# A change to a kernel

A Trainium2 kernel in raw Bass. Each change is traced through the code before it is run; then its result is given, and at the end why.

## The inputs

From the reference program:

~~~python
D_MODEL = 1024
BATCH = 1
SEQ = 512
DEPTH = 2
F32 = jnp.float32
N_BRANCH = 4
ROPE_THETA = 500000.0
NORM_EPS = 1e-6
Q_BLOCK = 128
NEG_INF = -1e30
GDN_HEADS = 4
GDN_DK = 64
GDN_DV = 64
GDN_CONV = 4
GDN_CHUNK = 64
MLA_HEADS = 4
MLA_Q_LORA = 256
MLA_KV_LORA = 128
MLA_NOPE = 64
MLA_ROPE = 32
MLA_DV = 64
RWKV_HEADS = 4
RWKV_DH = 64
RWKV_DECAY_LORA = 64
RWKV_AAA_LORA = 64
RWKV_GATE_LORA = 128
RWKV_GN_EPS = 64e-5
DSA_HEADS = 4
DSA_DH = 64
IDX_HEADS = 8
IDX_DH = 64
IDX_TOPK_MAX = 256
D_FF = 4 * D_MODEL
GDN_QKV = 2 * GDN_HEADS * GDN_DK + GDN_HEADS * GDN_DV
GDN_SPLITS = (GDN_QKV, GDN_HEADS, GDN_HEADS, GDN_HEADS * GDN_DV)
MLA_SPLITS = (MLA_Q_LORA, MLA_KV_LORA, MLA_ROPE)
RWKV_W = RWKV_HEADS * RWKV_DH
RWKV_SPLITS = (RWKV_W, RWKV_W, RWKV_W, RWKV_DECAY_LORA, RWKV_AAA_LORA, RWKV_GATE_LORA)
DSA_W = DSA_HEADS * DSA_DH
DSA_SPLITS = (IDX_HEADS * IDX_DH, IDX_DH, IDX_HEADS, DSA_W, DSA_W, DSA_W)
GATE_SPLITS = (D_MODEL,) * N_BRANCH
~~~

The reference program's inputs, by name, type and shape:

~~~text
x: float32 [1, 512, 1024]
positions: int32 [1, 512]
mix_norm_g: float32 [2, 1024]
w_in: float32 [2, 1024, 7920]
gdn_conv_w: float32 [2, 4, 768]
gdn_a_log: float32 [2, 4]
gdn_dt_bias: float32 [2, 4]
gdn_norm_g: float32 [2, 64]
mla_q_norm_g: float32 [2, 256]
mla_kv_norm_g: float32 [2, 128]
mla_w_uq: float32 [2, 256, 384]
mla_w_ukv: float32 [2, 128, 512]
rwkv_mu: float32 [2, 1024]
rwkv_w0: float32 [2, 256]
rwkv_w_w2: float32 [2, 64, 256]
rwkv_a0: float32 [2, 256]
rwkv_w_a2: float32 [2, 64, 256]
rwkv_w_g2: float32 [2, 128, 256]
rwkv_k_k: float32 [2, 256]
rwkv_k_a: float32 [2, 256]
rwkv_r_k: float32 [2, 4, 64]
rwkv_ln_w: float32 [2, 256]
rwkv_ln_b: float32 [2, 256]
w_out_gdn: float32 [2, 256, 1024]
w_out_mla: float32 [2, 256, 1024]
w_out_rwkv: float32 [2, 256, 1024]
w_out_dsa: float32 [2, 256, 1024]
w_o: float32 [2, 1024, 1024]
mlp_norm_g: float32 [2, 1024]
w_up: float32 [2, 1024, 4096]
w_down: float32 [2, 4096, 1024]
final_norm_g: float32 [1024]
~~~

## The kernel

This version passes the check below. Parts that the changes do not touch are left out, as marked.

~~~python
from contextlib import ExitStack
from itertools import chain
import numpy as np
import concourse.bass as bass
from concourse import mybir
ALU = mybir.AluOpType
ACT = mybir.ActivationFunctionType
F32 = mybir.dt.float32
F32R = mybir.dt.float32r
I32 = mybir.dt.int32
AX_X = mybir.AxisListType.X
P = 128
T = 512
D = 1024
L = 2
KT = D // P
TT = T // P
C = 64
NC = T // C
H = 4
M = TT * H
# ... lines 22 to 30 left out
LEVELS = (8, 16, 32)
BLOCK = 8
# ... lines 33 to 62 left out
def _constants():
# ... lines 64 to 73 left out
    half = lambda a: np.asarray(a, np.float32)[np.arange(P) % C, :C]
# ... lines 75 to 113 left out
    at, cols = 0, []
# ... lines 115 to 119 left out
    return np.ascontiguousarray(np.concatenate(cols, axis=1))
# ... lines 121 to 130 left out
def build(nc, x_in, pos_in, wstream, par_in, const_in, tabs, x_dram, out):
    ctx = ExitStack()
    with ctx:
# ... lines 134 to 158 left out
        with nc.sbuf_tensor("arena", [P, AQ * T], F32) as arena:
            pass
        parts = sb("parts", [P, 4, KT, T], F32R)
        def ar(q, shape, at=0):
            n = int(np.prod(shape))
            v = arena[:, q * T + at:q * T + at + n]
            if len(shape) == 1:
                return v
            names = " ".join("abcd"[:len(shape)])
            return v.rearrange(f"p ({names}) -> p {names}", **{k: s for k, s in zip("abcd", shape)})
        xT = ar(AQ - KT, (KT, T))
        def cst(name):
            a, w = CONST[name]
            return consts[:, a:a + w]
# ... lines 173 to 178 left out
        S, per, before, key = {}, {}, {}, {}
# ... lines 180 to 189 left out
        a_full = sem("a_full")
        f_full = sem("f_full")
        v_full = sem("v_full")
# ... lines 193 to 208 left out
        for name, n in (
            ("split_hi", NU), ("split_lo", NU),
            ("n_sq", 16), ("n_acc", 14), ("n_var", 2), ("n_rec", 1), ("n_rs", 1), ("n_g", 8), ("n_hi", 16), ("n_h", 16),
# ... lines 212 to 218 stand in the diff
            ("g_l2s", 1), ("g_qk", 1), ("g_t1", 1), ("g_sp", 1), ("g_t2", 1), ("g_g", 2), ("g_feat", 6), ("g_gc", 1),
            ("g_row", 2), ("g_d", 2), ("g_prep", 1),
# ... lines 221 to 233 left out
        def at(l, name, k):
            return l * per[key[name]] + before[name] + k
# ... lines 236 to 241 left out
            def next(self, pool, done, value=None):
                i = self.used[pool] % len(self.pools[pool])
                self.used[pool] += 1
                sem_, emptied = self.reader[pool][i]
                if value is None:
                    self.counts[key[done]] = self.counts.get(key[done], 0) + 1
                    value = self.counts[key[done]]
                self.reader[pool][i] = (S[done], value)
                return self.pools[pool][i], sem_, emptied
# ... lines 251 to 253 left out
            def next(self):
                self.n += 1
                return self.n
            def bank(self):
                return self.banks[(self.n - 1) % len(self.banks)]
        def compact(V, i):
            n = M * BLOCK
            return V["y"].rearrange("p m c -> p (m c)")[:, i * n:(i + 1) * n].rearrange("p (m c) -> p m c", c=BLOCK)
        def of_parity(view, hp):
            return view.rearrange("p (k x) c -> p k x c", x=2)[:, :, hp, :]
        def quarter(i):
            return slice(i * C, (i + 1) * C)
# ... lines 266 to 268 left out
        R = dict(
            rw=ar(0, (4, T + 1)), rm=ar(9, (8, T)), sw=ar(5, (2, T)), cs=ar(7, (2, T)), a=ar(35, (2, T)), g=ar(29, (2, T)),
            p=ar(17, (2, T)), pi=ar(19, (2, T)), pe=ar(21, (2, T)), kk=ar(23, (2, T)), tmp=ar(25, (2, T)),
            rt=ar(27, (2, T)), et=ar(0, (2, T)), bd=ar(31, (2, T)), kd=ar(33, (2, T)),
            bh=ar(39, (2, T)), kh=ar(41, (2, T)), bon=ar(43, (2, T)),
# ... lines 274 to 280 stand in the diff
            ci=mg[:, 0:6, :], zi=mg[:, 4:6, :], co=ar(31, (6, T)), z=ar(13, (2, T)), sig=ar(37, (6, T)), sq=ar(0, (4, T)), rs=ar(37, (4, T)),
            egc=ar(15, (2, T)), ers=ar(17, (2, T)), beta=ar(19, (2, T)), kb=ar(0, (2, T)), rt=ar(2, (2, T)), et=ar(4, (2, T)),
            bh=ar(21, (2, T)), vb=ar(23, (2, T)), d=ar(7, (M, C)), u=ar(37, (M, C)), arb=ar(39, (M, C)),
            e_tok=ar(15, (TT, 256)), v_tok=ar(19, (TT, 256)), b_tok=ar(17, (TT, 256)),
            x=ar(25, (M, C)), y=ar(27, (M, C)), t=ar(29, (M, C)),
            wt=ar(0, (2, T)), up=ar(4, (TT, 256)), o=ar(7, (2, T)), sq2=ar(9, (2, T)),
            g_wide=ar(41, (M * C,)), b_wide=ar(43, (M * C,)),
# ... lines 288 to 314 left out
        def _(sp):
            sp.dma_start(consts[:, 0:2 * P], const_in[:, 0:2 * P]).then_inc(const_here, 16)
            for half in range(2):
                cols = slice(half * D // 2, (half + 1) * D // 2)
                sp.dma_start(xin[:, :, cols], x_in.rearrange("(t p) d -> p t d", p=P)[:, :, cols]).then_inc(x_here[half], 16)
# ... lines 320 to 348 left out
        def _(pool):
            pool.dma_start(par[:], par_in[0]).then_inc(par_here, 16)
            for g in range(L * NU):
                l, u = divmod(g, NU)
                pool.wait_ge(S["split_hi"], g + 1)
                for half in range(2):
                    ks = slice(4 * half, 4 * half + 4)
                    raw = ring[:, g % RING, ks, :]
                    ins = nc.gpsimd.tensor_tensor(w_lo[:, g % SPLIT, ks, :], raw, w_hi[:, g % SPLIT, ks, :].bitcast(F32), ALU.subtract)
# ... lines 358 to 374 left out
        def _(pe):
# ... lines 376 to 384 left out
            def split_product(g, b, hi, lo, sem_name=None, k0=0, between=None):
                s = g % SPLIT
                for k in range(KT):
                    if sem_name:
# ... lines 389 to 396 stand in the diff
                return ins
            def feat_group(want, l, hi, lo, pool, done, sem_name=None, k0=0):
# ... lines 399 to 402 left out
            def mean_square(l):
# ... lines 404 to 406 left out
                mm(b[:], cst("ones"), sums[1], start=True, stop=True).then_inc(v_full, 1)
# ... lines 408 to 421 left out
            def gate(l, br, m, between=None):
                g = begin_unit(("merge", br, m), l)
                b, reader, emptied = banks.next("a", "mg_sig")
                pe.wait_ge(reader, emptied)
                split_product(g, b, h_hi, h_lo, between=between).then_inc(a_full, 1)
                return merges_to(g)
            def gates(l, br, i):
                return [gate(l, br, 2 * i), gate(l, br, 2 * i + 1)]
            def merge(l, br, slot, i, output=None):
                numbers = gates(l, br, i)
# ... lines 432 to 490 left out
            def pair_matrices(lhs, rhs, x):
                b0, reader, emptied = banks.next("v", x + "_mat")
                pe.wait_ge(reader, emptied)
                b1, reader, emptied = banks.next("v", x + "_mat")
                pe.wait_ge(reader, emptied)
                for k in range(TT * 2):
                    t, f = divmod(k, 2)
                    for p_ in range(2):
                        cols = quarter(2 * t + p_)
                        last0 = mm(b0[quarter(p_), k * C:(k + 1) * C], lhs[0:C, f, cols], rhs[0:C, f, cols], start=True, stop=True)
                        last1 = mm(b1[quarter(p_), k * C:(k + 1) * C], lhs[C:P, f, cols], rhs[C:P, f, cols], start=True, stop=True)
                last0.then_inc(v_full, 1)
                last1.then_inc(v_full, 1)
            def chunk_products(pool, done, half, lhs, rhs):
                b, reader, emptied = banks.next(pool, done)
                pe.wait_ge(reader, emptied)
                for k in range(M // 2):
                    m = half * M // 2 + k
                    for p_ in range(2):
                        ins = mm(b[quarter(p_), k * C:(k + 1) * C], lhs[quarter(p_), m, :], rhs(m, p_), start=True, stop=True)
                ins.then_inc(v_full if pool == "v" else a_full, 1)
            def spread_rows(l, x, V):
                b, reader, emptied = banks.next("v", x + "_e")
                pe.wait_ge(reader, emptied)
                pe.wait_ge(S[x + "_uc"], at(l, x + "_uc", 1))
                uc, at_ = compact(V, 0), 0
                for k in range(BLOCK - 1):
                    n = M * (BLOCK - 1 - k)
# ... lines 519 to 560 stand in the diff
                for c in range(NC):
                    t, par_ = divmod(c, 2)
                    rows = slice(par_ * C, (par_ + 1) * C)
                    if c:
                        pe.wait_ge(S[x + "_s"], at(l, x + "_s", c))
                    b0, reader, emptied = banks.next("v", x + "_ws")
                    pe.wait_ge(reader, emptied)
                    b1, reader, emptied = banks.next("v", x + "_ws")
                    pe.wait_ge(reader, emptied)
                    for f in range(2):
                        last0 = mm(b0[rows, quarter(f)], V["wt"][0:C, f, c * C:(c + 1) * C], state[0:C, f, :], start=True, stop=True)
                        last1 = mm(b1[rows, quarter(f)], V["wt"][C:P, f, c * C:(c + 1) * C], state[C:P, f, :], start=True, stop=True)
                    last0.then_inc(v_full, 1)
                    last1.then_inc(v_full, 1)
# ... lines 575 to 580 left out
                    cols = [slice(h * C, (h + 1) * C) for h in range(H)]
# ... lines 582 to 607 left out
            def block_sums(l, need, k, src, tiles, done, pool="v"):
                pe.wait_ge(S[need], at(l, need, k))
                for i in range(tiles):
                    b, reader, emptied = banks.next(pool, done)
                    pe.wait_ge(reader, emptied)
                    mm(b[:], cst("blocks"), src[:, i, :], start=True, stop=True).then_inc(a_full if pool == "a" else v_full, 1)
            def attention(l, x, scores, fill):
                V = Dv if x == "d" else Mv
                steps = [(qt, h) for qt in range(TT) for h in range(H)]
                for i in range(len(steps) + 3):
                    if i < len(steps) and i % 2 == 0:
                        qt, h = steps[i]
                        n = (qt + 1) * P
                        b0, reader, emptied = banks.next("v", x + "_ss")
                        pe.wait_ge(reader, emptied)
                        b1, reader, emptied = banks.next("v", x + "_ss")
                        pe.wait_ge(reader, emptied)
                        last0, last1 = scores(b0[:, 0:n], b1[:, 0:n], h // 2, slice(qt * P, n), slice(0, n))
                        last0.then_inc(v_full, 1)
                        last1.then_inc(v_full, 1)
# ... lines 628 to 656 left out
            for l in range(L):
# ... lines 658 to 705 left out
                for t in range(TT):
                    ins = nc.tensor.transpose(b[:, t * P:(t + 1) * P], misc[:, 1, t * P:(t + 1) * P], cst("ident"))
# ... lines 708 to 712 left out
                pe.wait_ge(S["r_feat"], at(l, "r_feat", 4))
                pair_matrices(R["bd"], R["et"], "r")
# ... lines 715 to 728 stand in the diff
                block_sums(l, "r_o", NC, R["o"], 2, "r_mean")
                numbers.append(gate(l, 2, 1))
                block_sums(l, "r_sq2", 1, R["sq"], 2, "r_gv", "a")
                more = [gate(l, 2, 2)]
                block_sums(l, "g_sq", 1, G["sq"], 4, "g_l2", "a")
                more.append(gate(l, 2, 3))
                pe.wait_ge(S["r_out"], at(l, "r_out", 1))
                merge_outputs(0, numbers)
# ... lines 737 to 749 left out
                mm(b[:, 0:M], cst("upto"), gsm[:, 4, :], start=True, stop=True).then_inc(v_full, 1)
                for half in range(2):
                    chunk_products("v", "g_row", half, G["g_of"], lambda m, p_: cst("upto")[quarter(p_), quarter(p_)])
                merge(l, 2, 0, 2)
                numbers = [gate(l, 2, 6)]
                pe.wait_ge(S["g_prep"], at(l, "g_prep", 1))
                pair_matrices(G["co"][:, 2:4, :], G["kb"], "g")
# ... lines 757 to 765 stand in the diff
                scan(l, "g", G, lambda: next(pieces))
                index_steps = iter([(qt, f) for qt in range(1, TT) for f in range(4)])
                def index_pair():
                    qt, f = next(index_steps)
                    n = (qt + 1) * P
                    b0, reader, emptied = banks.next("a", "d_sc")
                    pe.wait_ge(reader, emptied)
                    b1, reader, emptied = banks.next("a", "d_sc")
                    pe.wait_ge(reader, emptied)
                    mm(b0[:, 0:n], Dv["iq"][0:C, f, qt * P:n], Dv["ik"][0:C, 0:n], start=True, stop=True).then_inc(a_full, 1)
                    mm(b1[:, 0:n], Dv["iq"][C:P, f, qt * P:n], Dv["ik"][C:P, 0:n], start=True, stop=True).then_inc(a_full, 1)
                for i in range(2, 10):
# ... lines 778 to 780 left out
                    if i == 3:
                        for nm in ("dup", "dup_rot"):
                            b, reader, emptied = banks.next("v", "d_ik")
                            pe.wait_ge(reader, emptied)
                            mm(b[:], cst(nm), misc[:, 1, :], start=True, stop=True).then_inc(v_full, 1)
                    for j in () if i == 2 else (0, 1) if i == 3 else (i - 2,):
# ... lines 787 to 790 left out
                        mm(b[:], cst("rot_d"), src, start=True, stop=True).then_inc(v_full, 1)
# ... lines 792 to 804 left out
                def indexed_merge(i):
                    numbers = []
# ... lines 807 to 823 left out
                mm(b[:], cst("ones"), Mv["sq"][:, 2, :], start=True, stop=True).then_inc(a_full, 1)
# ... lines 825 to 832 left out
                for nm in ("rep_m", "rep_rot"):
                    b, reader, emptied = banks.next("v", "m_krb")
                    pe.wait_ge(reader, emptied)
                    mm(b[:], cst(nm)[64:96, :], misc[64:96, 1, :], start=True, stop=True).then_inc(v_full, 1)
# ... lines 837 to 843 left out
                mm(b[:], cst("rot_q"), Mv["q"][:, 2, :], start=True, stop=True).then_inc(v_full, 1)
# ... lines 845 to 856 left out
                numbers = []
# ... lines 858 to 873 left out
                numbers = []
# ... lines 875 to 910 left out
        def _(act):
            act_fn = nc.scalar.activation
            filled = Filled(bank_a)
# ... lines 914 to 926 stand in the diff
                        act.wait_ge(a_full, filled.next())
                        b = filled.bank()
                        if nm == "v_tokz":
                            for p in range(2):
                                rows = slice(p * C, (p + 1) * C)
                                last = act_fn(V[nm][rows, 2 * half:2 * half + 2, p, :],
                                              b[rows, :].rearrange("p (t n) -> p t n", n=256), ACT.Copy)
                        else:
# ... lines 935 to 949 stand in the diff
                    b = filled.bank()
                    act_fn(V["o"][:, :, c * C:(c + 1) * C], b[:, 0:P].rearrange("p (f n) -> p f n", n=C), ACT.Copy).then_inc(S[x + "_o"], 1)
                    fill(c)
# ... lines 953 to 963 left out
            def piecewise_sig(l, i):
                if i in GATE_STEPS and GATE_STEPS.index(i) % 6 == 5:
# ... lines 966 to 969 left out
                    act_fn(sg[:, n % GATES, :], filled_f.bank()[:], ACT.Copy).then_inc(S["mg_raw"], 1)
# ... lines 971 to 978 left out
            def split_next():
                g = units[0]
                if g < L * NU:
                    act.wait_ge(w_here[g % RING], 16 * (g // RING + 1))
                    act_fn(w_hi[:, g % SPLIT, :, :], ring[:, g % RING, :, :],
                           ACT.Copy).then_inc(S["split_hi"], 1)
# ... lines 985 to 989 left out
            def take_tokens(m):
                act.wait_ge(a_full, filled.next())
                b = filled.bank()
                act_fn(xout[:, :, m * P:(m + 1) * P], b[:].rearrange("p (t n) -> p t n", n=P), ACT.Copy).then_inc(S["o_tok"], 1)
            def norm_root(l, parts=True):
                act.wait_ge(S["n_rec"], at(l, "n_rec", 1))
                act_fn(root, root, ACT.Sqrt).then_inc(S["n_rs"], 1)
                if parts:
                    for k in range(KT):
                        act.wait_ge(S["n_g"], at(l, "n_g", k + 1))
                        act_fn(h_hi[:, k, :], mg[:, k, :], ACT.Copy).then_inc(S["n_hi"], 1)
            def attention(l, x, V, slot, fill):
                steps = [(qt, h) for qt in range(TT) for h in range(H)]
                for i in range(len(steps) + 3):
# ... lines 1004 to 1009 left out
                    if 2 <= i < len(steps) + 2:
# ... lines 1011 to 1014 left out
                        act_fn(V["pt"][:, j % 4, 0:qt + 1, :], b[:, 0:(qt + 1) * P].rearrange("p (k n) -> p k n", n=P), ACT.Copy).then_inc(S[x + "_pt"], 1)
                    if i >= 4 and i % 2 == 0:
# ... lines 1017 to 1019 left out
                        act_fn(yo[:, slot, h // 2, qt * P:(qt + 1) * P], b[:, 0:P], ACT.Copy).then_inc(S[x + "_y"], 1)
                    fill(i)
            def inverse_roots(dst, scales, eps, sums, roots):
                for i, scale in enumerate(scales):
                    act.wait_ge(a_full, filled.next())
                    b = filled.bank()
                    act_fn(dst[:, i, :], b[:], ACT.Ln, scale=scale, bias=cst(eps)).then_inc(S[sums], 1)
                act.wait_ge(S[sums], sums_done(sums, len(scales)))
                act_fn(dst, dst, ACT.Exp, scale=-0.5).then_inc(S[roots], 1)
# ... lines 1029 to 1039 left out
            for l in range(L):
                norm_root(l)
                if l == 0:
                    for i in range(2):
                        act.wait_ge(S["tab_arg"], i + 1)
                        act_fn(POS["sin"][:, i, :], POS["red"][:, i, :], ACT.Sin)
                        act_fn(POS["cos"][:, i, :], POS["red"][:, i, :], ACT.Sin, scale=0.5).then_inc(S["tab_sin"], 1)
                def take_rw(i):
# ... lines 1048 to 1051 left out
                    act_fn(R["rw"][:, i % 4, 1:T + 1], b[:], ACT.Copy).then_inc(S["r_in"], 1)
                    split_next()
                def take_low_rank(name, bias):
                    for f in range(2):
# ... lines 1056 to 1059 left out
                        else:
                            act_fn(R[name][:, f, :], b[:], ACT.Copy).then_inc(S["r_lora"], 1)
# ... lines 1062 to 1079 left out
                act_fn(R["p"], R["cs"], ACT.Exp, scale=-DECAY).then_inc(S["r_dec"], 1)
                act_fn(R["pi"], R["cs"], ACT.Exp, scale=DECAY).then_inc(S["r_dec"], 1)
                act.wait_ge(S["r_ex"], at(l, "r_ex", 1))
                act_fn(R["pe"], R["sw"], ACT.Exp, scale=-DECAY).then_inc(S["r_dec"], 1)
                take_rw(7)
                for i in range(2):
                    act.wait_ge(a_full, filled.next())
                    b = filled.bank()
                    act_fn(misc[:, i, :], b[:], ACT.Copy).then_inc(S["misc_in"], 1)
# ... lines 1089 to 1091 left out
                act_fn(ab[:, :, :], b[:].rearrange("p (t n) -> p t n", n=P)[:, :, 96:112], ACT.Copy).then_inc(S["ab_in"], 1)
                for i in range(6):
                    act.wait_ge(a_full, filled.next())
                    b = filled.bank()
                    act_fn(G["ci"][:, i, :], b[:], ACT.Copy).then_inc(S["g_in"], 1)
                    split_next()
                    if i == 3:
                        act_fn(gsm[:, 5, :], ab[:, :, 4:8], ACT.Sigmoid)
                        act.wait_ge(S["g_t1"], at(l, "g_t1", 1))
                        act_fn(gsm[:, 1, :], gsm[:, 1, :], ACT.Exp).then_inc(act_step, 1)
                        act_fn(sml[:, 8:12], pr("a_log"), ACT.Exp).then_inc(S["g_t2"], 1)
                        act.wait_ge(act_step, l + 1)
# ... lines 1104 to 1111 stand in the diff
                        act.wait_ge(f_full, filled_f.next())
                        act.wait_ge(S["g_conv"], at(l, "g_conv", 5 if c == 3 else 6))
                        act_fn(G["zi"][:, c // 4, :], filled_f.bank()[:], ACT.Copy).then_inc(S["g_z"], 1)
# ... lines 1115 to 1126 left out
                for i in range(6):
# ... lines 1128 to 1131 left out
                    act_fn(dst, b[:], ACT.Exp if i < 4 else ACT.Copy).then_inc(S["g_feat"], 1)
                for half in range(2):
                    ms = slice(half * M // 2, (half + 1) * M // 2)
                    act.wait_ge(S["g_row"], at(l, "g_row", half + 1))
                    act_fn(G["d"][:, ms, :], G["d"][:, ms, :], ACT.Exp).then_inc(S["g_d"], 1)
                merge_sig(l)
                merge_sig(l, 1)
# ... lines 1139 to 1145 stand in the diff
                        act.wait_ge(f_full, filled_f.next())
                        act_fn(Dv["iq"][:, c // 4, :], filled_f.bank()[:], ACT.Copy).then_inc(S["d_in"], 1)
                        split_next()
# ... lines 1149 to 1159 left out
                for i in range(2, 10):
# ... lines 1161 to 1164 left out
                    if i < 8:
                        dst = Dv["iq"][:, i, :] if i < 4 else Dv["q"][:, i - 4, :] if i < 6 else Dv["k"][:, i - 6, :]
                        act_fn(dst, b[:], ACT.Copy).then_inc(S["d_in"], 1)
                    else:
                        act_fn(Dv["vf"][:, i - 8, :], b[:], ACT.Copy).then_inc(S["d_vf"], 1)
# ... lines 1170 to 1172 left out
                for half in range(2):
                    act.wait_ge(a_full, filled.next())
                    b = filled.bank()
                    act_fn(Dv["v"][:, 2 * half:2 * half + 2, :], b[:].rearrange("p (t n) -> p t n", n=256), ACT.Copy).then_inc(S["d_v"], 1)
# ... lines 1177 to 1181 left out
                for j in range(2):
                    act.wait_ge(a_full, filled.next())
                    b = filled.bank()
                    act_fn(Mv["cq"][:, j, :], b[:], ACT.Copy).then_inc(S["m_in"], 1)
# ... lines 1186 to 1190 left out
                for i in range(3):
                    act.wait_ge(a_full, filled.next())
                    b = filled.bank()
                    act_fn(Mv["q"][:, i, :], b[:], ACT.Copy).then_inc(S["m_q"], 1)
                act.wait_ge(S["d_acc"], at(l, "d_acc", 24))
                for f in range(2):
                    act.wait_ge(a_full, filled.next())
                    b = filled.bank()
                    act_fn(Mv["k"][:, f, :], b[:], ACT.Copy).then_inc(S["m_k"], 1)
                for half in range(2):
                    act.wait_ge(a_full, filled.next())
                    b = filled.bank()
                    act_fn(Mv["v"][:, 2 * half:2 * half + 2, :], b[:].rearrange("p (t n) -> p t n", n=256), ACT.Copy).then_inc(S["m_v"], 1)
# ... lines 1204 to 1213 left out
                for i in range(4):
                    if i > 1:
                        merge_sig(l)
                    for m in range(mg_tile, mg_tile + 2):
                        act.wait_ge(S["mg_done"], at(l, "mg_done", 24 + m + 1))
                        act_fn(mg_hi[:, m, :], mg[:, m, :], ACT.Copy).then_inc(S["mg_hi"], 1)
                    mg_tile += 2
                act.wait_ge(x_back, 16 * (l + 1))
                for m in range(8):
                    act.wait_ge(S["wo_done"], at(l, "wo_done", m + 1))
                    act_fn(h_hi[:, m, :], xT[:, m, :], ACT.Copy, scale=pr("mlp_g", m)).then_inc(S["n_hi"], 1)
# ... lines 1225 to 1250 left out
            for t in (2, 3):
                act_fn(xout[:, t, :], xout[:, t, :], ACT.Copy, scale=root[:, t:t + 1]).then_inc(o_out_act, 1)
        @block.vector
        def _(dve):
# ... lines 1255 to 1261 left out
            def link(ins):
                ins.then_inc(dve_step, 1)
                dve.wait_ge(dve_step, reached("step"))
            def tt(out_, a, b, op):
                link(v.tensor_tensor(out_, a, b, op))
# ... lines 1267 to 1270 left out
            MUL, ADD, SUB = ALU.mult, ALU.add, ALU.subtract
# ... lines 1272 to 1286 left out
            def norm(l, gain):
# ... lines 1288 to 1292 left out
                for k in range(KT):
                    dve.wait_ge(S["n_hi"], at(l, "n_hi", k + 1))
                    v.tensor_tensor(h_lo[:, k, :], mg[:, k, :], h_hi[:, k, :].bitcast(F32), SUB).then_inc(S["n_h"], 1)
            def low_part(l, k):
                dve.wait_ge(S["n_hi"], at(l, "n_hi", KT + k + 1))
                v.scalar_tensor_tensor(h_lo[:, k, :], xT[:, k, :], pr("mlp_g", k), h_hi[:, k, :].bitcast(F32), MUL, SUB).then_inc(S["n_h"], 1)
# ... lines 1299 to 1304 left out
            def bank3(b, n):
                return b[:].rearrange("p (m n) -> p m n", n=n)
            def wide(mask):
                return cst(mask).unsqueeze(1).to_broadcast([P, M // 2, C])
            def masked(x, dst, mask):
                for hp in range(2):
                    dve.wait_ge(v_full, filled.next())
                    b = filled.bank()
                    v.tensor_tensor(of_parity(dst, hp), bank3(b, C), mask(hp), MUL).then_inc(S[x + "_mat"], 1)
                    dve.wait_ge(S[x + "_mat"], reached(x + "_mat"))
            def block_columns(x, V):
                tt(V["x"], V["u"], cst("blocks_c").unsqueeze(1).to_broadcast([P, M, C]), MUL)
                v.tensor_reduce(compact(V, 0), V["x"].rearrange("p m (b j) -> p m j b", j=BLOCK), AX_X, ADD).then_inc(S[x + "_uc"], 1)
            def block_inverses(x, V):
                xc = compact(V, 1)
                link(v.tensor_copy(xc, cst("eye_b").unsqueeze(1).to_broadcast([P, M, BLOCK])))
                dve.wait_ge(v_full, filled.next())
                b, at_ = filled.bank(), 0
                for k in range(BLOCK - 1):
                    n = BLOCK - 1 - k
                    product = compact(V, 2)[:, :, 0:n]
                    ins = v.tensor_tensor(product, b[:, at_:at_ + M * n].rearrange("p (m c) -> p m c", c=n),
                                          xc[:, :, k:k + 1].to_broadcast([P, M, n]), MUL)
                    if k == BLOCK - 2:
                        ins.then_inc(S[x + "_e"], 1)
# ... lines 1330 to 1360 stand in the diff
                dve.wait_ge(S[x + "_u"], at(l, x + "_u", 2))
                for c in range(NC):
                    t, par_ = divmod(c, 2)
                    rows = slice(par_ * C, (par_ + 1) * C)
                    for hp in range(2):
                        dve.wait_ge(v_full, filled.next())
                        b = filled.bank()
                        heads = lambda a_: a_.rearrange("p (f x n) -> p f x n", f=2, x=2)[:, :, hp, :]
                        v.tensor_tensor(heads(un_z[rows, par_, :]), heads(V["up"][rows, t, :]),
                                        b[rows, 0:P].rearrange("p (f n) -> p f n", f=2), SUB).then_inc(S[x + "_ws"], 1)
# ... lines 1371 to 1373 left out
                    for f in range(2):
                        ins = v.scalar_tensor_tensor(out=state[:, f, :], in0=state[:, f, :], scalar=pc[:, f, c:c + 1],
# ... lines 1376 to 1432 left out
            for l in range(L):
# ... lines 1434 to 1480 left out
                v.tensor_tensor(R["sw"], R["cs"], R["sw"], SUB).then_inc(S["r_ex"], 1)
# ... lines 1482 to 1537 left out
                    for _ in range(2 if c == 0 else 1 if c < 7 else 0):
                        next(late_steps)
                dve.wait_ge(S["g_sp"], at(l, "g_sp", 1))
# ... lines 1541 to 1557 stand in the diff
                    b = filled.bank()
                    v.scalar_tensor_tensor(R["o"][:, f, :], b[:], -1.0 / C, R["o"][:, f, :], MUL, ADD).then_inc(S["r_mean"], 1)
                    dve.wait_ge(S["r_mean"], reached("r_mean"))
                v.tensor_tensor(R["sq"], R["o"], R["o"], MUL).then_inc(S["r_sq2"], 1)
                dve.wait_ge(S["r_sq2"], reached("r_sq2"))
                dve.wait_ge(S["g_sig"], at(l, "g_sig", 6))
                tt(G["co"][:, 0:2, :], mg[:, 6:8, :], G["sig"][:, 0:2, :], MUL)
                tt(G["co"][:, 2:6, :], mg[:, 0:4, :], G["sig"][:, 2:6, :], MUL)
                v.tensor_tensor(G["sq"], G["co"][:, 0:4, :], G["co"][:, 0:4, :], MUL).then_inc(S["g_sq"], 1)
# ... lines 1567 to 1586 left out
                for half in range(2):
                    ms = slice(half * M // 2, (half + 1) * M // 2)
# ... lines 1589 to 1591 left out
                    v.tensor_tensor(G["d"][:, ms, :], G["d"][:, ms, :], wide("shut_c"), ADD).then_inc(S["g_row"], 1)
# ... lines 1593 to 1598 left out
                link(v.tensor_copy(pc[:], G["egc"].rearrange("p f (c k) -> p f c k", k=C)[:, :, :, C - 1]))
                tt(G["kb"], k_, G["beta"], MUL)
                tt(G["rt"], q_, G["egc"], MUL)
                tt(G["et"], G["kb"], G["egc"], MUL)
                tt(G["bh"], k_, G["ers"], MUL)
                v.tensor_tensor(G["vb"], v_, G["beta"], MUL).then_inc(S["g_prep"], 1)
                dve.wait_ge(S["g_prep"], reached("g_prep"))
                merge(l, True)
                dve.wait_ge(S["g_d"], at(l, "g_d", 2))
                masked("g", G["u"], lambda hp: of_parity(G["d"], hp))
# ... lines 1609 to 1617 stand in the diff
                dve.wait_ge(S["g_sq2"], reached("g_sq2"))
                dve.wait_ge(S["g_gs"], at(l, "g_gs", 1))
# ... lines 1620 to 1699 left out
                v.tensor_tensor(Mv["sq"][:, 2, :], misc[:, 0, :], misc[:, 0, :], MUL).then_inc(S["m_sq"], 1)
# ... lines 1701 to 1717 left out
                v.tensor_copy(Mv["bias"][:, 3 * P:T], cst("causal")).then_inc(S["m_bias"], 1)
# ... lines 1719 to 1838 left out
        at, n = PAR[name]
# ... lines 1840 to 1880 left out
~~~

## The check

Each version is built for the chip and then run in the instruction-level simulator with its race detector on. The run must end, and the outputs must be finite and agree with the reference within bounds. A version can fail by a data race, a semaphore race, a deadlock, NaN or inf, wrong values, a read of memory that it has not written, or a refusal by the build. The simulator fills memory that was never written with NaN and refuses most reads of bytes that still belong to an earlier tile.

## Change 1, to the kernel above

~~~diff
--- before.py
+++ after.py
@@ -212,7 +212,7 @@
             ("x_t", 0), ("o_tok", 0), ("o_out", 0), ("tab", 0), ("tab_sin", 0), ("tab_arg", 0),
             ("r_in", 8), ("r_zero", 1), ("r_mix", 8), ("r_act", 2), ("r_lora", 6), ("r_cum", 1), ("r_dec", 3),
             ("r_ex", 1), ("r_sq", 1), ("r_l2", 2), ("r_l2s", 1), ("r_bsq", 2), ("r_bon", 2), ("r_feat", 4),
-            ("r_tok", 8), ("r_mat", 8), ("r_uc", 1), ("r_e", 1), ("r_x1", 2), ("r_ti", 2), ("r_y", 6), ("r_t", 4), ("r_x", 6),
+            ("r_tok", 8), ("r_mat", 8), ("r_uc", 1), ("r_e", 1), ("r_sol", 1), ("r_x1", 2), ("r_ti", 2), ("r_y", 6), ("r_t", 4), ("r_x", 6),
             ("r_wt", 2), ("r_y1", 2), ("r_u", 2), ("r_ws", 2 * NC), ("r_s", NC), ("r_o", NC),
             ("r_mean", 2), ("r_sq2", 1), ("r_gv", 2), ("r_gs", 1), ("r_out", 1),
             ("g_in", 6), ("g_z", 2), ("g_conv", 6), ("g_sig", 6), ("g_sq", 1), ("g_l2", 4),
@@ -274,7 +274,7 @@
             e_tok=ar(17, (TT, 256)), b_tok=ar(19, (TT, 256)), k_tok=ar(21, (TT, 256)), v_tokz=ar(23, (TT, 2, 256)),
             u=ar(9, (M, C)), ark=ar(5, (M, C)), arb=ar(7, (M, C)), akk=ar(11, (M, C)),
             x=ar(35, (M, C)), y=ar(37, (M, C)), t=ar(15, (M, C)),
-            wt=ar(13, (2, T)), y1=ar(15, (TT, 256)), up=ar(17, (TT, 256)), o=ar(9, (2, T)), sq=ar(11, (2, T)),
+            wt=ar(13, (2, T)), y1=ar(15, (TT, 256)), up=ar(0, (TT, 256)), o=ar(9, (2, T)), sq=ar(11, (2, T)),
         )
         G = dict(
             g_of=gsm[:, 4, :].unsqueeze(2).to_broadcast([P, M, C]),
@@ -389,8 +389,8 @@
                         pe.wait_ge(S[sem_name], k0 + k + 1)
                     mm(b[:], w_hi[:, s, k, :], hi[:, k, :], start=k == 0, stop=False)
                     mm(b[:], w_hi[:, s, k, :], lo[:, k, :], start=False, stop=False)
-                if between:
-                    between()
+                    if between and k + 1 == between[0]:
+                        between[1]()
                 pe.wait_ge(S["split_lo"], g + 1)
                 for k in range(KT):
                     ins = mm(b[:], w_lo[:, s, k, :], hi[:, k, :], start=False, stop=k == KT - 1)
@@ -519,42 +519,50 @@
                     ins = mm(b[:, at_:at_ + n], cst(f"row{k}"), uc[:, :, k + 1:BLOCK], start=True, stop=True)
                     at_ += n
                 ins.then_inc(v_full, 1)
-            def invert(l, x, V, fill):
+            def invert(l, x, V, before_last=None):
                 for half in range(2):
                     pe.wait_ge(S[x + "_x1"], at(l, x + "_x1", half + 1))
                     chunk_products("a", x + "_ti", half, V["x"], lambda m, p_: cst("ident")[quarter(p_), quarter(p_)])
                 for n in range(len(LEVELS)):
+                    last = n == len(LEVELS) - 1
                     for half in range(2):
                         if n:
                             pe.wait_ge(S[x + "_t"], at(l, x + "_t", 2 * (n - 1) + half + 1))
                         else:
                             pe.wait_ge(S[x + "_ti"], at(l, x + "_ti", half + 1))
                         chunk_products("v", x + "_y", half, V["u"], lambda m, p_: V["t"][quarter(p_), m, :])
+                    if last and before_last:
+                        before_last()
                     for half in range(2):
                         pe.wait_ge(S[x + "_y"], at(l, x + "_y", 2 * n + half + 1))
                         if n:
                             pe.wait_ge(S[x + "_x"], at(l, x + "_x", 2 * (n - 1) + half + 1))
-                        if n < len(LEVELS) - 1:
-                            chunk_products("v", x + "_t", half, V["x"], lambda m, p_: V["y"][quarter(p_), m, :])
-                    for half in range(2):
+                        chunk_products("v", x + "_x" if last else x + "_t", half, V["y"] if last else V["x"],
+                                       lambda m, p_: V["x" if last else "y"][quarter(p_), m, :])
+                    for half in range(0 if last else 2):
                         chunk_products("v", x + "_x", half, V["y"], lambda m, p_: V["x"][quarter(p_), m, :])
-                    fill(n)
             def through(l, x, V, rhs):
-                pe.wait_ge(S[x + "_x"], at(l, x + "_x", 2 * len(LEVELS)))
-                b0, reader, emptied = banks.next("a", x + "_wt")
-                pe.wait_ge(reader, emptied)
-                b1, reader, emptied = banks.next("a", x + "_wt")
-                pe.wait_ge(reader, emptied)
-                for k in range(2 * TT):
-                    f, t = divmod(k, TT)
-                    for hp in range(2):
-                        h = 2 * f + hp
-                        last0 = mm(b0[quarter(hp), k * C:(k + 1) * C], V["e_tok"][0:C, t, quarter(h)], V["x"][0:C, t * H + h, :], start=True, stop=True)
-                        last1 = mm(b1[quarter(hp), k * C:(k + 1) * C], V["e_tok"][C:P, t, quarter(h)], V["x"][C:P, t * H + h, :], start=True, stop=True)
+                wt = None
+                for half in range(2):
+                    pe.wait_ge(S[x + "_x"], at(l, x + "_x", 2 * (len(LEVELS) - 1) + half + 1))
+                    if x == "r":
+                        pe.wait_ge(S["r_y1"], at(l, "r_y1", half + 1))
+                    if half == 0:
+                        chunk_products("a", x + "_u", 0, V["x"], lambda m, p_: rhs[quarter(p_), m // H, quarter(m % H)])
+                        b0, reader, emptied = banks.next("a", x + "_wt")
+                        pe.wait_ge(reader, emptied)
+                        b1, reader, emptied = banks.next("a", x + "_wt")
+                        pe.wait_ge(reader, emptied)
+                    for f in range(2):
+                        for t in (2 * half, 2 * half + 1):
+                            k = f * TT + t
+                            for hp in range(2):
+                                h = 2 * f + hp
+                                last0 = mm(b0[quarter(hp), k * C:(k + 1) * C], V["e_tok"][0:C, t, quarter(h)], V["x"][0:C, t * H + h, :], start=True, stop=True)
+                                last1 = mm(b1[quarter(hp), k * C:(k + 1) * C], V["e_tok"][C:P, t, quarter(h)], V["x"][C:P, t * H + h, :], start=True, stop=True)
                 last0.then_inc(a_full, 1)
                 last1.then_inc(a_full, 1)
-                for half in range(2):
-                    chunk_products("a", x + "_u", half, V["x"], lambda m, p_: rhs[quarter(p_), m // H, quarter(m % H)])
+                chunk_products("a", x + "_u", 1, V["x"], lambda m, p_: rhs[quarter(p_), m // H, quarter(m % H)])
             def scan(l, x, V, fill):
                 pe.wait_ge(S[x + "_s0"], at(l, x + "_s0", 1))
                 pe.wait_ge(S[x + "_wt"], at(l, x + "_wt", 2))
@@ -715,14 +723,14 @@
                 transposes((R["et"],), "r")
                 pair_matrices(R["kd"], R["et"], "r")
                 transposes((R["rm"][:, 4:6, :], R["bh"], R["kh"]), "r")
-                numbers = [gate(l, 2, 0, lambda: spread_rows(l, "r", R))]
+                numbers = [gate(l, 2, 0, (4, lambda: spread_rows(l, "r", R)))]
                 pair_matrices(R["kd"], R["rt"], "r")
                 pair_matrices(R["bd"], R["rt"], "r")
-                invert(l, "r", R, lambda n: None)
-                pe.wait_ge(S["r_tok"], at(l, "r_tok", 8))
-                for half in range(2):
-                    chunk_products("v", "r_y1", half, R["akk"], lambda m, p_: R["v_tokz"][quarter(p_), m // H, p_, quarter(m % H)])
-                pe.wait_ge(S["r_y1"], at(l, "r_y1", 2))
+                def akk_values():
+                    pe.wait_ge(S["r_tok"], at(l, "r_tok", 8))
+                    for half in range(2):
+                        chunk_products("v", "r_y1", half, R["akk"], lambda m, p_: R["v_tokz"][quarter(p_), m // H, p_, quarter(m % H)])
+                invert(l, "r", R, akk_values)
                 through(l, "r", R, R["y1"])
                 pieces = unit_pieces(l, [("gd", 6), ("gd", 7)], "g_z")
                 scan(l, "r", R, lambda: next(pieces))
@@ -757,9 +765,9 @@
                 transposes((G["et"],), "g")
                 pair_matrices(G["co"][:, 2:4, :], G["co"][:, 0:2, :], "g")
                 transposes((G["vb"], G["bh"]), "g")
-                numbers.append(gate(l, 2, 7, lambda: spread_rows(l, "g", G)))
+                numbers.append(gate(l, 2, 7, (8, lambda: spread_rows(l, "g", G))))
                 merge_outputs(0, numbers)
-                invert(l, "g", G, lambda n: None)
+                invert(l, "g", G)
                 pe.wait_ge(S["g_tok"], at(l, "g_tok", 6))
                 through(l, "g", G, G["v_tok"])
                 pieces = unit_pieces(l, [("ds", 0), ("ds", 1)], "d_in")
@@ -914,13 +922,17 @@
             filled_f = Filled(bank_f)
             def bank_m(b):
                 return b[:].rearrange("p (m n) -> p m n", n=C)
-            def invert(l, x, V, fill):
+            def spread_blocks(l, x, V):
+                act.wait_ge(S[x + "_sol"], at(l, x + "_sol", 1))
+                for j in range(C // BLOCK):
+                    cols = slice(j * BLOCK, (j + 1) * BLOCK)
+                    ins = act_fn(V["x"][:, :, cols], compact(V, 1), ACT.Copy, scale=cst("blocks_c")[:, j * BLOCK:j * BLOCK + 1])
+                ins.then_inc(S[x + "_x1"], 2)
+            def invert(l, x, V):
                 for half in range(2):
                     act.wait_ge(a_full, filled.next())
                     b = filled.bank()
                     act_fn(V["t"][:, half * M // 2:(half + 1) * M // 2, :], bank_m(b), ACT.Copy).then_inc(S[x + "_ti"], 1)
-                for n in range(len(LEVELS)):
-                    fill(n)
             def tok(l, x, V, names):
                 for nm in names:
                     for half in range(2):
@@ -935,15 +947,17 @@
                             last = act_fn(V[nm][:, 2 * half:2 * half + 2, :], b[:].rearrange("p (t n) -> p t n", n=256), ACT.Copy)
                         last.then_inc(S[x + "_tok"], 1)
             def after_inverse(l, x, V):
+                wt = V["wt"].rearrange("p f (t x c) -> p (f t) x c", x=2, c=C)
+                def take_u(half):
+                    act.wait_ge(a_full, filled.next())
+                    b = filled.bank()
+                    act_fn(V["up"][:, 2 * half:2 * half + 2, :], b[:].rearrange("p (t n) -> p t n", n=256), ACT.Copy).then_inc(S[x + "_u"], 1)
+                take_u(0)
                 for p_ in range(2):
                     act.wait_ge(a_full, filled.next())
                     b = filled.bank()
-                    wt = V["wt"].rearrange("p f (t x c) -> p (f t) x c", x=2, c=C)
                     act_fn(wt[:, :, p_, :], bank_m(b), ACT.Copy).then_inc(S[x + "_wt"], 1)
-                for half in range(2):
-                    act.wait_ge(a_full, filled.next())
-                    b = filled.bank()
-                    act_fn(V["up"][:, 2 * half:2 * half + 2, :], b[:].rearrange("p (t n) -> p t n", n=256), ACT.Copy).then_inc(S[x + "_u"], 1)
+                take_u(1)
             def outputs(l, x, V, fill):
                 for c in range(NC):
                     act.wait_ge(a_full, filled.next())
@@ -1104,8 +1118,9 @@
                         act_fn(gsm[:, 1, :], gsm[:, 1, :], ACT.Ln, bias=1.0).then_inc(S["g_sp"], 1)
                 act.wait_ge(S["r_feat"], at(l, "r_feat", 4))
                 tok(l, "r", R, ("e_tok", "v_tokz", "b_tok", "k_tok"))
+                spread_blocks(l, "r", R)
                 merge_sig(l, 1)
-                invert(l, "r", R, lambda n: None)
+                invert(l, "r", R)
                 after_inverse(l, "r", R)
                 def conv_sigmoid(c):
                     if c in (3, 7):
@@ -1139,7 +1154,7 @@
                 act.wait_ge(S["g_prep"], at(l, "g_prep", 1))
                 tok(l, "g", G, ("e_tok", "v_tok", "b_tok"))
                 merge_sig(l, 1)
-                invert(l, "g", G, lambda n: None)
+                invert(l, "g", G)
                 after_inverse(l, "g", G)
                 def take_first(c):
                     if c in (3, 7):
@@ -1330,31 +1345,38 @@
                         dve.wait_ge(S[x + "_e"], reached(x + "_e"))
                     else:
                         link(ins)
-                    tt(xc[:, :, k + 1:BLOCK], xc[:, :, k + 1:BLOCK], product, SUB)
+                    ins = v.tensor_tensor(xc[:, :, k + 1:BLOCK], xc[:, :, k + 1:BLOCK], product, SUB)
+                    if k == BLOCK - 2 and x + "_sol" in S:
+                        ins.then_inc(S[x + "_sol"], 1)
+                    else:
+                        link(ins)
                     at_ += M * n
+            def block_diagonal(x, V):
+                xc = compact(V, 1)
                 for half in range(2):
                     ms = slice(half * M // 2, (half + 1) * M // 2)
                     shape = [P, M // 2, C // BLOCK, BLOCK]
                     v.tensor_tensor(V["x"][:, ms, :].rearrange("p m (b j) -> p m b j", j=BLOCK), xc[:, ms, :].unsqueeze(2).to_broadcast(shape),
                                     cst("blocks_c").rearrange("p (b j) -> p b j", j=BLOCK).unsqueeze(1).to_broadcast(shape), MUL).then_inc(S[x + "_x1"], 1)
                     dve.wait_ge(S[x + "_x1"], reached(x + "_x1"))
-            def invert(l, x, V, fill):
+            def invert(l, x, V, before_last=None):
                 halves = [slice(half * M // 2, (half + 1) * M // 2) for half in range(2)]
                 for n, s in enumerate(LEVELS):
+                    last = n == len(LEVELS) - 1
                     for ms in halves:
                         dve.wait_ge(v_full, filled.next())
                         b = filled.bank()
                         v.tensor_tensor(V["y"][:, ms, :], bank3(b, C), wide(f"level{s}_c"), MUL).then_inc(S[x + "_y"], 1)
-                    if n < len(LEVELS) - 1:
-                        for ms in halves:
-                            dve.wait_ge(v_full, filled.next())
-                            b = filled.bank()
-                            v.tensor_tensor(V["t"][:, ms, :], V["t"][:, ms, :], bank3(b, C), SUB).then_inc(S[x + "_t"], 1)
+                    if last and before_last:
+                        before_last()
+                    for ms in () if last else halves:
+                        dve.wait_ge(v_full, filled.next())
+                        b = filled.bank()
+                        v.tensor_tensor(V["t"][:, ms, :], V["t"][:, ms, :], bank3(b, C), SUB).then_inc(S[x + "_t"], 1)
                     for ms in halves:
                         dve.wait_ge(v_full, filled.next())
                         b = filled.bank()
                         v.tensor_tensor(V["x"][:, ms, :], V["x"][:, ms, :], bank3(b, C), SUB).then_inc(S[x + "_x"], 1)
-                    fill(n)
             def scan(l, x, V, fill):
                 v.memset(state[:], 0.0).then_inc(S[x + "_s0"], 1)
                 dve.wait_ge(S[x + "_s0"], reached(x + "_s0"))
@@ -1541,17 +1563,17 @@
                 stt(gsm[:, 2, :], gsm[:, 0, :], 0.0, gsm[:, 1, :], ALU.max, ADD)
                 stt(th(4), th(2), -1.0, sml[:, 8:12].unsqueeze(1).to_broadcast([P, TT, H]), MUL, MUL)
                 masked("r", R["u"], lambda hp: wide("before_c"))
-                dve.wait_ge(S["r_tok"], at(l, "r_tok", 8))
                 block_columns("r", R)
                 masked("r", R["akk"], lambda hp: wide("before_c"))
                 block_inverses("r", R)
                 masked("r", R["ark"], lambda hp: wide("upto_c"))
                 masked("r", R["arb"], lambda hp: wide("upto_c"))
-                invert(l, "r", R, lambda n: None)
-                for half in range(2):
-                    dve.wait_ge(v_full, filled.next())
-                    b = filled.bank()
-                    v.tensor_scalar(R["y1"][:, 2 * half:2 * half + 2, :], b[:].rearrange("p (t n) -> p t n", n=256), -1.0, None, MUL).then_inc(S["r_y1"], 1)
+                def negate_akk_values():
+                    for half in range(2):
+                        dve.wait_ge(v_full, filled.next())
+                        b = filled.bank()
+                        v.tensor_scalar(R["y1"][:, 2 * half:2 * half + 2, :], b[:].rearrange("p (t n) -> p t n", n=256), -1.0, None, MUL).then_inc(S["r_y1"], 1)
+                invert(l, "r", R, negate_akk_values)
                 scan(l, "r", R, late_conv)
                 for f in range(2):
                     dve.wait_ge(v_full, filled.next())
@@ -1609,9 +1631,10 @@
                 block_columns("g", G)
                 masked("g", G["arb"], lambda hp: of_parity(G["d"], hp))
                 block_inverses("g", G)
+                block_diagonal("g", G)
                 merge(l, True)
                 dve.wait_ge(S["g_tok"], at(l, "g_tok", 6))
-                invert(l, "g", G, lambda n: None)
+                invert(l, "g", G)
                 scan(l, "g", G, lambda c: None)
                 dve.wait_ge(S["g_o"], at(l, "g_o", NC))
                 v.tensor_tensor(G["sq2"], G["o"], G["o"], MUL).then_inc(S["g_sq2"], 1)
~~~

### Trace

1. The diff, hunk by hunk.
 - Name table: adds `("r_sol", 1)`.
 - `R["up"]` moves from slots 17-18 to slots 0-1.
 - `split_product`: `between` becomes a pair (k count, call).
 - PE `invert`: new `before_last`; the last level's x products are interleaved with their waits.
 - PE `through`: order becomes u0, wt0, wt1, u1, with waits per half.
 - PE r section: `akk_values` moves inside `invert`; the r gate spreads after k=3, the g gate after k=7.
 - ACT: new `spread_blocks` writes `V["x"]` and adds 2 to `r_x1`; `after_inverse` is reordered; `tok` is followed by the spread.
 - DVE: the last subtraction increments `r_sol`; `block_diagonal` is split out, used for g only; the `r_tok` wait is removed; y1 is written before the last x.

2. `between`. For r, `k + 1 == 4` holds once, so `spread_rows` sits after eight matmuls of the gate's group. The spread takes a "v" bank, the gate an "a" bank. A `first_mm` clears bits only in its own bank, so the gate's sum survives. Spread columns: 16*(7+6+5+4+3+2+1) = 448, inside 512. For g, 8 gives the old place.

3. Does the ACT wait on `r_sol` close a cycle? The chain is ACT `spread_blocks` <- DVE `block_inverses` <- PE `spread_rows` inside gate(2,0) <- `split_hi` of that unit and an emptied "a" bank. Before the change, ACT's next step after `tok` was `merge_sig(l, 1)`, which needs that whole gate, so the splits it needs were already issued before this point. The "a" readers ahead of the gate are the `tok` copies, also earlier on ACT. `spread_rows` needs `r_uc`, which DVE gives after `masked("r", R["u"], ...)`; its "v" bank waits on the first mask of u, also ahead of `block_inverses`. No cycle.

4. Is the spread right in value? For j=0..7 it writes `V["x"][:, :, 8j:8j+8]`, shape [P,16,8], from `compact(V, 1)`, [P,16,8], times column 8j of `blocks_c`. The old form multiplied by `blocks_c` at each (b, j), constant within a block as a block mask. The constants' builder is left out, but the name and the use in `block_columns` make it the block mask. A [P,1] scale on a Copy is legal; the MLP gain copy has that form. ACT's view of the constants is ordered through `r_sol`, since DVE read `blocks_c` before it.

5. `V["x"]` and `V["y"]` across engines. DVE wrote x in `block_columns` and reduced it before `r_sol`. ACT reads y[128:256]. DVE next writes y at level 0 after `v_full` of the y product, which needs `r_ti` from ACT, issued after the spread on the strict FIFO ACT queue and after PE had waited for `r_x1`. Between the last subtraction and that write of y, DVE writes ark (5-6) and arb (7-8), not xc, so the missing link exposes nothing. PE waits `r_x1` at 1 and 2; the single +2 from the last of eight copies meets both.

6. Is `then_inc(..., 2)` legal on a compute instruction? The Trainium skill's overview says compute semaphores step by 1, while DMA ones step by 16. Every other printed compute increment is 1. The printed lines show no builder check that refuses 2, so this stays a risk of H. Also, `r_x1` may share a physical semaphore with `g_x1` (`per[key[name]]`); the grouping and the body of `reached` are left out. Layer totals remain 2 for r and 2 for g, so PE's `at` values hold. DVE's `reached("g_x1")` may count its own calls; that cannot be decided from the printed lines.

7. The removed `r_tok` wait on DVE. What did it guard? The transposes read et (0-1), rm 4:6 (13-14), bh (39-40), kh (41-42). DVE may write, before they end, u (9-10), x (35-36), the first two compact parts in 37 and akk (11-12). None overlaps. y (37-38) stops short of 39. y1 (15-16) comes late. The pair products read bd (31-32), kd (33-34), rt (27-28), also clear. PE's own `akk_values` keeps `pe.wait_ge(S["r_tok"], ... 8)` for `v_tokz`.

8. y1 shares slots 15-16 with t. At n=2 PE issues y0, y1 products, the last readers of t; DVE waits `v_full` for both before `negate_akk_values` writes. The last level has no t update. So t is dead. akk read by PE: PE had waited for `r_t` up to 4 for the level-2 products, and DVE produced those after masked akk. Ordered.

9. Bank order on "v" at n=2: PE emits y0, y1, akk0, akk1, x0, x1; DVE takes y, y, negate, negate, x, x. Equal. At n=0 and n=1: y, y, t, t, x, x on both sides. For the last x, PE waits `r_y` 5 and `r_x` 3 for half 0, then 6 and 4. DVE's subtraction into half 0 may run beside PE's half 1 product, but m 0..7 and m 8..15 are separate columns, and each product has its own bank.

10. `through` for r. Half 0 waits `r_x` 5 and `r_y1` 1; the u product uses m 0..7 and y1 tokens 0-1; wt uses t=0,1, so x entries 0..7. Half 1 waits 6 and 2, t=2,3, entries 8..15. k = f*4+t covers 0..7 as before. b0 and b1 are written in both halves without an increment until the end, so ACT does not read early. a_full order u0, b0, b1, u1 matches `take_u(0)`, two wt copies, `take_u(1)`. ACT never has to empty an unfinished bank for u1: u0 is taken first, and the wt banks are signalled before u1 asks for its own.

11. Does `take_u(0)` overwrite anything live? With up at 17 it would have hit slot 17, read by half 0 of wt, of e_tok (17-18), which half 1 of wt still reads in slot 18; slots 0-1 avoid that. Their former tenant et was last read by PE before the gate, far ahead of the u product on PE. The next tenant `G["sq"]` is written by DVE after the scan's reads of up. `late_conv` is partly left out; `mg` and sig lie elsewhere. For g, up is 4-5 over et (transposed already), and e_tok is at 15. wt for r at 13-14 replaces rm 4:6, already transposed.

12. The g path. `"g_sol"` is absent from the table, so `link(ins)` holds, then `block_diagonal` gives `g_x1` 1 and 2 as before; `g_tok` 6 waits remain on PE before `through`. ACT has no spread for g.

13. Weighing: buffers, banks and counts close. The riskiest new access is the early y1 write over t, closed by the two `dve.wait_ge(v_full, filled.next())` of the level-2 y masks. Open are the +2 increment and the unseen grouping of `r_x1` with `g_x1`. The forecast is that the version passes.

Verdict before the run: it passes the check (chance of passing: 73 in 100).

### Result

The version passed the check.

## Why change 1 passed

A near version failed with a data race:

~~~text
RaceCondition: Single-core race (core 0)
WRITE(arena) without proper synchronization with prior op READ(arena) which is PE instruction #962, but this WRITE is only synchronized with PE instructions through #961.
Prior Instruction I-2701 :  PE Matmult wait:S[r_ti]>=2 out=[dt.float32@bank_a1_set:[[512, 64], [1, 64]]] in=[dt.float32@arena_set+17920:[[23040, 64], [1, 64]], dt.float32@arena_set+8704:[[23040, 64], [1, 64]]] start_tensor_calc=True stop_tensor_calc=True tile_size=(64, 64) tile_position=(0, 0) 
[cut]
~~~

From that version to this one:

~~~diff
--- before.py
+++ after.py
@@ -275,5 +275,5 @@
             u=ar(9, (M, C)), ark=ar(5, (M, C)), arb=ar(7, (M, C)), akk=ar(11, (M, C)),
             x=ar(35, (M, C)), y=ar(37, (M, C)), t=ar(15, (M, C)),
-            wt=ar(13, (2, T)), y1=ar(15, (TT, 256)), up=ar(17, (TT, 256)), o=ar(9, (2, T)), sq=ar(11, (2, T)),
+            wt=ar(13, (2, T)), y1=ar(15, (TT, 256)), up=ar(0, (TT, 256)), o=ar(9, (2, T)), sq=ar(11, (2, T)),
         )
         G = dict(
~~~

Moving the first u product ahead of the wt matmuls is the most fragile place. ACT's `take_u(0)` waits for the u product on `a_full` and then writes `V["up"]`. PE goes on to read `V["e_tok"]` for both halves of wt, and `e_tok` lies at slots 17-18. With `up=ar(0, (TT, 256))` the two do not meet. Slots 0-1 held `et`, whose last PE readers stand before the r gate.

The near version differs only in `up=ar(17, ...)`. The message names a Matmult that reads arena+8704 (17*512, `e_tok`) and arena+17920 (35*512, `x`) into `bank_a1_set`. That is the first wt matmul. Its wait `r_ti>=2` is likely the reader of the recycled "a" bank. The WRITE is synchronized only through #961, likely the u product's last matmul; the writer is not named and is likely `take_u(0)`.

In the kernel before the change `up` also lay at 17. There `through` issued every wt matmul before the u products, and matmuls complete in program order, so the `a_full` count for u also covered the `e_tok` reads. The deciding rule, from the message, is that a write by one engine over bytes that another engine reads needs a wait covering that engine's last earlier read of them.

The trace in hindsight. The forecast was right. Step 11 decided it: with `up` at 17, `take_u(0)` would have hit `e_tok`, "which half 1 of wt still reads"; but the slot it writes, 17, is the one that half 0 reads. The message shows the first wt matmul of half 0 unordered with the write. The run settles step 6's doubts for the build and simulator: the increment of 2 was accepted, and the unseen grouping of `r_x1` with `g_x1` did no harm. It settles neither for the chip. Step 3's order of splits on ACT, step 4's reading of `blocks_c` and step 11's remark on `late_conv` rested partly on left-out lines.

To carry over. When a product is issued earlier so that its result is copied out sooner, check whether the destination shares arena slots with an operand of the matmuls it overtook, because the wait on its bank no longer covers their reads.
